# A change to a kernel

A Trainium2 kernel in raw Bass. Each change is traced through the code before it is run; then its result is given, and at the end why.

## The inputs

From the reference program:

~~~python
D_MODEL = 1024
BATCH = 1
SEQ = 1024
DEPTH = 1
SSM_D_INNER = D_MODEL
SSM_HEAD_DIM = 64
SSM_HEADS = SSM_D_INNER // SSM_HEAD_DIM
SSM_GROUPS = 4
SSM_STATE = 128
SSM_CONV = 4
SSM_CHUNK = 128
SSM_CONV_DIM = SSM_D_INNER + 2 * SSM_GROUPS * SSM_STATE
ATT_D = D_MODEL
ATT_HEAD_DIM = 64
ATT_HEADS = ATT_D // ATT_HEAD_DIM
ATT_BLOCK = 128
RMS_EPS = 1e-6
IN_SPLITS = (SSM_D_INNER, SSM_CONV_DIM, SSM_HEADS, ATT_D, ATT_D, ATT_D, ATT_HEADS, ATT_D, D_MODEL, D_MODEL)
IN_COLS = SSM_D_INNER + SSM_CONV_DIM + SSM_HEADS + 4 * ATT_D + ATT_HEADS + 2 * D_MODEL
CONV_CH = D_MODEL // 2
CONV_WIDTH = 31
DA_HEADS = 4
DA_HEAD_DIM = 64
DA_V_DIM = 2 * DA_HEAD_DIM
ATTN_W = DA_HEADS * DA_V_DIM
N_BRANCH = 2
COL_CONV = 2 * CONV_CH
COL_Q = DA_HEADS * 2 * DA_HEAD_DIM
COL_K = DA_HEADS * 2 * DA_HEAD_DIM
COL_V = ATTN_W
COL_GATE = N_BRANCH * D_MODEL
IN_COLS_2 = COL_CONV + COL_Q + COL_K + COL_V + COL_GATE
N_GROUPS = 4
EXPERTS_PER_GROUP = 8
TOP_K_IN_GROUP = 2
Q_BLOCK = 128
def setup_inputs(seed=0):
    out = dict(first_inputs(seed))
    for name, value in second_inputs(seed + 1).items():
        if name != "x":
            out[name + "_2"] = value
    return out
def setup_inputs(seed=0):
    import zlib
    import numpy as np
    out = dict(_drawn_inputs(seed))
    spreads = {}
    factors = {'conv_dw_b_2': 3.686,
     'conv_ln_b_2': 6.175,
     'q_norm_g_2': 3.197,
     'k_norm_g_2': 3.254,
     'lambda_q1_2': 3.608,
     'lambda_k1_2': 8.0,
     'b_router_group_2': 3.933,
     'b_router_expert_2': 7.66}
    for name, (base, spread) in spreads.items():
        noise = np.random.default_rng([zlib.crc32(name.encode()), seed]).standard_normal(out[name].shape)
        drawn = base * np.exp(spread * noise) if base else spread * noise
        out[name] = __import__('jax').numpy.asarray(drawn.astype(out[name].dtype))
    for name, factor in factors.items():
        out[name] = (out[name] * factor).astype(out[name].dtype)
    return out
~~~

## The kernel

This version passes the check below. Parts that the changes do not touch are left out, as marked.

~~~python
from collections import namedtuple
from contextlib import ExitStack, contextmanager, nullcontext
import concourse.bass as bass
from concourse import mybir
F32 = mybir.dt.float32
F32R = mybir.dt.float32r
BF16 = mybir.dt.bfloat16
I32 = mybir.dt.int32
U32 = mybir.dt.uint32
ACT = mybir.ActivationFunctionType
ALU = mybir.AluOpType
AX = mybir.AxisListType
P = 128
SEQ = 1024
D = 1024
TT = SEQ // P
KC = D // P
BANK = 512
# ... lines 19 to 48 left out
    def __init__(self, eng, sem, base=0):
        self.eng, self.sem, self.base, self.n = eng, sem, base, 0
# ... lines 51 to 57 left out
class Chip:
# ... lines 59 to 66 left out
        self.upto = sb("upto", [P, P])
        self.before = sb("before", [P, P])
# ... lines 69 to 106 left out
    def stage(self, within=None):
        if within is not None:
            yield within
# ... lines 110 to 121 left out
HALVES = (0, 2, 4, 6, 1, 3, 5, 7)
def cols(ap):
    return ap.rearrange("(k p) n -> p k n", p=P)
class Start:
    def __init__(self, c, ctx, src, dst, xn):
        self.c, self.nc = c, c.nc
        S = lambda n: c.sem(ctx, "st_" + n)
# ... lines 129 to 136 stand in the diff
        self.one = c.small[:, 24:25]
    def weights(self, act):
        pass
# ... lines 140 to 146 stand in the diff
def phase_start(c, st, gain_dram, src_dram, within):
    nc = c.nc
    pair = lambda ap, g: ap[:, 2 * g:2 * g + 2]
    with nullcontext(within) as (ctx, block):
        @block.sync
        def _(sp):
            rows = src_dram.rearrange("(t p) d -> p t d", p=P)
# ... lines 154 to 161 stand in the diff
                         (c.identb, 0.0), (c.maskb, 0.0), (c.maskTb, 0.0)):
                pool.memset(m[:], v).then_inc(st.filled, 1)
            pool.wait_ge(st.filled, 7)
            one = [[-1, P]]
            up = [[1, P]]
            for m in (c.ident, c.identb):
                pool.affine_select(out=m[:], in_=m[:], compare_op=ALU.not_equal, fill=1.0, base=0,
                                   pattern=one, channel_multiplier=1).then_inc(st.shaped, 1)
            pool.affine_select(out=c.upto[:], in_=c.upto[:], compare_op=ALU.is_ge, fill=0.0, base=0,
                               pattern=up, channel_multiplier=-1).then_inc(st.shaped, 1)
            pool.affine_select(out=c.before[:], in_=c.before[:], compare_op=ALU.is_gt, fill=0.0,
                               base=0, pattern=up, channel_multiplier=-1).then_inc(st.shaped, 1)
            pool.affine_select(out=c.maskb[:], in_=c.maskb[:], compare_op=ALU.is_ge, fill=NEG,
                               base=0, pattern=one, channel_multiplier=1).then_inc(st.shaped, 1)
            pool.affine_select(out=c.maskTb[:], in_=c.maskTb[:], compare_op=ALU.is_ge, fill=NEG,
# ... lines 177 to 188 stand in the diff
            nc.scalar.activation(st.one, st.one, ACT.Sqrt)
            for g in range(TT // 2):
                act.wait_ge(st.loaded[g], 16)
                for t in (2 * g, 2 * g + 1):
                    nc.scalar.activation(st.xn[:, t, :], st.src[:, t, :], ACT.Square,
                                         accum_out=st.ss[:, t:t + 1]).then_inc(st.squared, 1)
                act.wait_ge(st.meaned, g + 1)
                nc.scalar.activation(pair(st.rstd, g), pair(st.rstd, g), ACT.Sqrt).then_inc(st.rooted, 1)
        @block.vector
        def _(dve):
            V = nc.vector
            def place(t):
                for h in range(2):
                    n = 2 * t + h
                    dve.wait_ge(st.turned, n + 1)
                    V.tensor_tensor(st.dst[:, 4 * h:4 * h + 4, t * P:(t + 1) * P],
                                    c.ps[:, n % 8, :].rearrange("p (k s) -> p k s", k=4),
                                    st.gain[:, 4 * h:4 * h + 4].unsqueeze(2).to_broadcast([P, 4, P]),
                                    ALU.mult).then_inc(st.placed, 1)
            V.memset(st.one, 1.0).then_inc(st.warm, 1)
            for g in range(TT // 2):
                dve.wait_ge(st.squared, 2 * g + 2)
                V.tensor_scalar(pair(st.rstd, g), pair(st.ss, g), 1.0 / D, EPS, ALU.mult, ALU.add)\
                    .then_inc(st.meaned, 1)
# ... lines 213 to 220 stand in the diff
                    place(2 * g - 2)
                    place(2 * g - 1)
            place(TT - 2)
            place(TT - 1)
        @block.tensor
        def _(pe):
# ... lines 227 to 233 stand in the diff
                    kk = 4 * h + k
                    mm = nc.tensor.transpose(c.ps[:, n % 8, k * P:(k + 1) * P],
                                             st.xn[:, t, kk * P:(kk + 1) * P], c.ident[:])
                mm.then_inc(st.turned, 1)
def bcast(row, n):
    return row.rearrange("(a n) -> a n", a=1).to_broadcast([P, n])
TOK = D + GROUPS * STATE
class Decays:
    STEP, CHAIN, ARGS = KC, 17, 20
    TILES = 4
    def __init__(self, c, ctx, hT, tmp):
# ... lines 245 to 258 left out
        self.turned = c.sem(ctx, "dec_turned")
        self.step, self.act_step = c.sem(ctx, "dec_step"), c.sem(ctx, "dec_act")
        self.st = Steps(self.nc.vector, self.step)
    def load(self, sp, w_in, dt_bias, a_log, d_skip, fgate_b):
        n2, wv = 2 * HEADS, cols(w_in)
        with self.nc.allow_non_contiguous_dma(reason="narrow columns and broadcasts, once"):
# ... lines 265 to 270 left out
    def on_tensor(self, pe, by_act, by_vec):
# ... lines 272 to 289 left out
        mm.then_inc(self.turned, 1)
        pe.wait_ge(self.step, 2)
    def on_vector(self, n):
        V, dve, W = self.nc.vector, self.nc.vector, self.st.then_wait
# ... lines 294 to 297 left out
        if n == 0:
            dve.wait_ge(self.logits, 1)
            W(V.tensor_copy(self.sums, self.ps))
            dve.wait_ge(self.turned, 1)
# ... lines 302 to 341 left out
        V, W = self.nc.vector, self.st.then_wait
# ... lines 343 to 347 left out
class TurnedBlocks:
    BLOCKS, BY_ACT, SUMS = TOK // P, (4, 6, 8, 10), 6
    def __init__(self, c, ctx, decays, acc, tok):
# ... lines 351 to 353 left out
        self.silued, self.turned = c.sem(ctx, "xt_silued"), c.sem(ctx, "xt_turned")
# ... lines 355 to 357 left out
    def on_tensor(self, pe, evicted):
        c, nc, d = self.c, self.nc, self.decays
        for b in range(self.BLOCKS):
# ... lines 361 to 371 left out
            mm.then_inc(self.turned, 1)
# ... lines 373 to 382 left out
    def on_scalar(self, act, tapped):
        A, d = self.nc.scalar, self.decays
        for b in self.BY_ACT:
            act.wait_ge(self.turned, b + 1)
            A.activation(*self.block(b), ACT.Identity).then_inc(self.by_act, 1)
# ... lines 388 to 391 left out
    def on_vector(self, dve):
        V, d = self.nc.vector, self.decays
        for b in self.on_dve:
            dve.wait_ge(self.turned, b + 1)
# ... lines 396 to 400 left out
class ForgetSums:
    def __init__(self, c, ctx, decays, tmp):
# ... lines 403 to 405 left out
        self.turned, self.step = c.sem(ctx, "fs_turned"), c.sem(ctx, "fs_step")
        self.stored = c.sem(ctx, "fs_stored")
        self.st = Steps(self.nc.vector, self.step)
    def on_tensor(self, pe):
# ... lines 410 to 413 left out
        mm.then_inc(self.turned, 1)
        pe.wait_ge(self.step, 1)
    def on_vector(self, dve):
        dve.wait_ge(self.turned, 1)
# ... lines 418 to 420 left out
        V, W = self.nc.vector, self.st.then_wait
# ... lines 422 to 435 left out
def phase_ssd(c, d, tok, bcT, y, region):
# ... lines 437 to 454 left out
    with ExitStack() as ctx:
        S = lambda n: c.sem(ctx, "ssd_" + n)
        cleared, laid, turned, high, low = S("cleared"), S("laid"), S("turned"), S("high"), S("low")
# ... lines 458 to 477 left out
        def _(act):
            act.wait_ge(turned, 1)
            nc.scalar.activation(rows, flat(OFF), ACT.Identity).then_inc(high, 1)
# ... lines 481 to 492 left out
        def _(pe):
# ... lines 494 to 522 left out
            def within(q):
# ... lines 524 to 548 left out
            x.then_inc(turned, 1)
# ... lines 550 to 565 left out
        def _(dve):
# ... lines 567 to 579 left out
            def weigh(q):
# ... lines 581 to 585 left out
                tt(m, m, c.ps[:, CB_BANK[i % 2], g * P:(g + 1) * P].unsqueeze(1)
                   .to_broadcast([P, HPG, P]), ALU.mult).then_inc(weighted, 1)
# ... lines 588 to 624 left out
def convolve_tap(dve, x, taps, bias, src, acc, tapped):
    n = taps.shape[2]
    b, back = divmod(x, n)
    w = taps[:, b, n - 1 - back:n - back]
    if back == 0:
        ins = dve.tensor_scalar(acc[:, b, :], src[:, b, :], w, bias[:, b:b + 1], ALU.mult, ALU.add)
    else:
        ins = dve.scalar_tensor_tensor(out=acc[:, b, back:], in0=src[:, b, 0:SEQ - back], scalar=w,
# ... lines 633 to 639 stand in the diff
    wp = [c.rounded(f"{name}_w{s}", region, 4 * BANK + s * 2 * BANK, BANK) for s in range(2)]
    tp = [c.rounded(f"{name}_t{s}", region, 8 * BANK + s * 2 * SEQ, SEQ) for s in range(2)]
    steps = [(j, k) for j, job in enumerate(jobs) for k in range(job[1].shape[1])]
    NS = len(steps)
    walk = lambda j: HALVES if halfway is not None and j == len(jobs) - 1 else range(TT)
    last = [sum(j[1].shape[1] for j in jobs[:n + 1]) - 1 for n in range(len(jobs))]
    on_act = [j[2] in ("act", "act_T") for j in jobs]
    bank = lambda ap, t: ap[t] if isinstance(ap, list) else ap[:, t, :]
    before = lambda n, act: TT * sum(1 for x in on_act[:n] if x == act)
    splits = [n for n, j in enumerate(jobs) if j[2] in ("split", "split_T")]
    with c.stage(within) as (ctx, block):
        kept = {n: c.sem(ctx, f"{name}_kept{n}") for n in splits}
        halved = c.sem(ctx, f"{name}_halved")
        wload = [c.sem(ctx, f"{name}_wload{s}") for s in range(2)]
        w_high, w_low = c.sem(ctx, f"{name}_w_high"), c.sem(ctx, f"{name}_w_low")
        t_high, t_low = c.sem(ctx, f"{name}_t_high"), c.sem(ctx, f"{name}_t_low")
# ... lines 656 to 661 left out
        def store(eng, j):
            eng.wait_ge(by_vec, before(j + 1, False))
            for part, to in zip(jobs[j][3], jobs[j][5]):
# ... lines 665 to 667 left out
        def _(sp):
            if after is not None:
                after.sync(sp)
            for u in range(NS // 2):
# ... lines 672 to 674 left out
                sp.dma_start(raw[u % 2], jobs[j][1][:, k:k + 2, :]).then_inc(wload[u % 2], 16)
                if k == 4 and j - 1 in splits:
                    store(sp, j - 1)
                if fetch is not None and u in fetch:
                    fetch[u](sp)
            if at_end is not None:
                at_end(sp, kept)
            for m in splits[-1:]:
                store(sp, m)
            if within is None:
# ... lines 685 to 687 left out
        def _(pool):
            if fill is not None:
                fill(pool, by_vec, kept)
            for j, job in enumerate(jobs[:-1]):
# ... lines 692 to 697 left out
        def _(pe):
            if begin is not None:
                begin.on_tensor(pe)
            for n, (j, k) in enumerate(steps):
                if halfway is not None and n >= NS - 2:
                    break
                s = n % 2
# ... lines 705 to 710 stand in the diff
                        after.tensor(pe, t)
                    if k == 0 and j >= 1:
                        pe.wait_ge(by_act if on_act[j - 1] else by_vec,
                                   before(j - 1, on_act[j - 1]) + t + 1)
                    if jobs[j][2].endswith("_T"):
                        a = [x[:, t // 2 * P:(t // 2 + 1) * P] for x in wp[s]]
                        b = [x[:, t % 2 * BANK:(t % 2 + 1) * BANK] for x in tp[s]]
                    else:
                        a, b = [x[:, t * P:(t + 1) * P] for x in tp[s]], wp[s]
# ... lines 720 to 730 left out
            def last_steps(s, t, stop):
                a = [x[:, t // 2 * P:(t // 2 + 1) * P] for x in wp[s]]
                b = [x[:, t % 2 * BANK:(t % 2 + 1) * BANK] for x in tp[s]]
# ... lines 734 to 738 left out
            if halfway is not None:
                pe.wait_ge(w_low, NS - 1)
                pe.wait_ge(t_low, NS - 1)
                for t in HALVES[4:]:
                    last_steps(0, t, False)
                for t in HALVES[:4]:
                    last_steps(0, t, False)
                    if t == 0:
                        pe.wait_ge(w_low, NS)
                        pe.wait_ge(t_low, NS)
# ... lines 749 to 751 left out
            if end is not None:
                end.on_tensor(pe, by_act)
        @block.scalar
        def _(act):
            def high_weights(n):
                s = n % 2
                act.wait_ge(wload[n // 2 % 2], 16 * (n // 4 + 1))
                nc.scalar.activation(wp[s][0], raw[n // 2 % 2][:, n % 2, :], ACT.Identity)\
                    .then_inc(w_high, 1)
            def high_parts(n):
                j, k = steps[n]
                s = n % 2
                if n == 0 and after is not None:
                    after.weights(act)
                    high_weights(n)
                    after.scalar(act)
                if n >= 2:
                    act.wait_ge(stepped, n - 1)
                if made_by and j in made_by:
                    act.wait_ge(by_vec, before(made_by[j], False) + 2 * k + 2)
                if j in gated_by:
# ... lines 773 to 779 stand in the diff
                for m in splits:
                    if m < j and jobs[m][3] is jobs[j][3]:
                        act.wait_ge(kept[m], 32)
                for t in range(TT):
                    act.wait_ge(product, TT * j + t + 1)
                    nc.scalar.activation(jobs[j][3][0][:, t * BANK:(t + 1) * BANK], c.ps[:, t, :],
                                         ACT.Identity, scale=jobs[j][6]).then_inc(halved, 1)
            for dst, src in move:
                nc.scalar.activation(dst, src, ACT.Identity).then_inc(moved, 1)
            for n in range(NS + 1):
                if n < NS:
                    high_parts(n)
                if beside is not None:
                    beside(n, tapped, by_act)
                j = steps[n - 1][0]
                if n >= 1 and n - 1 == last[j] and on_act[j]:
                    for t in range(TT):
                        act.wait_ge(product, TT * j + t + 1)
                        nc.scalar.activation(bank(jobs[j][3], t), c.ps[:, t, :], jobs[j][4])\
# ... lines 799 to 801 left out
            if end is not None:
                end.on_scalar(act, tapped)
        @block.vector
        def _(dve):
            V = nc.vector
            def low_weights(n):
                s = n % 2
                dve.wait_ge(w_high, n + 1)
                V.tensor_tensor(wp[s][1], raw[n // 2 % 2][:, n % 2, :], wp[s][0].bitcast(F32),
                                ALU.subtract).then_inc(w_low, 1)
            def low_parts(n):
                j, k = steps[n]
# ... lines 814 to 822 stand in the diff
                begin.on_vector(dve)
            pairs = 0
            for n in range(NS + max(1, trailing)):
                if n < NS:
                    low_parts(n)
                if aside is not None:
                    aside(n, tapped, by_act, by_vec, moved)
                if n > NS or n == 0 or n - 1 != last[steps[n - 1][0]]:
                    continue
                j = steps[n - 1][0]
                kind, dst, other = jobs[j][2:5]
# ... lines 834 to 837 left out
                for x, t in enumerate(walk(j)):
# ... lines 839 to 841 left out
                    src = c.ps[:, t, :]
                    if kind in ("mul", "mul_T"):
                        y = V.tensor_tensor(bank(dst, t), src, other[:, t, :], ALU.mult)
                    elif kind == "add":
                        y = V.tensor_tensor(dst[:, t, :], src, dst[:, t, :], ALU.add)
                    elif j in splits:
                        dve.wait_ge(halved, TT * splits.index(j) + t + 1)
                        part = slice(t * BANK, (t + 1) * BANK)
                        y = V.scalar_tensor_tensor(out=dst[1][:, part], in0=src, scalar=jobs[j][6],
                                                   in1=dst[0][:, part].bitcast(F32), op0=ALU.mult,
                                                   op1=ALU.subtract)
                    elif j < len(jobs) - 1:
                        y = V.tensor_tensor(other[:, t, :], src, other[:, t, :], ALU.mult)
                    else:
                        V.tensor_tensor(other[:, t, :], src, other[:, t, :], ALU.mult)\
# ... lines 857 to 861 left out
            if end is not None:
                end.on_vector(dve)
    return Dense(product, by_act, by_vec, kept, w_low, NS, tapped, by_pool)
class GatedTurn:
    STEP, BY_ACT = 3 * KC, (1, 4, 7, 10, 12, 14)
# ... lines 867 to 871 left out
        self.ss, self.rstd = c.small[:, 0:TT * GROUPS], c.small[:, 32:32 + TT * GROUPS]
        self.gain = c.small[:, 64:64 + KC]
        S = lambda n: c.sem(ctx, "gt_" + n)
        self.loaded, self.gated, self.squared, self.meaned = (
            S("loaded"), S("gated"), S("squared"), S("meaned"))
        self.rooted, self.inverted, self.scaled = S("rooted"), S("inverted"), S("scaled")
        self.turned, self.placed, self.by_act = S("turned"), S("placed"), S("by_act")
        self.on_dve = [n for n in range(2 * TT) if n not in self.BY_ACT]
    def load(self, sp, gain):
        with self.nc.allow_non_contiguous_dma(reason="a gain vector by chunks"):
            sp.dma_start(self.gain, gain.rearrange("(k p) -> p k", p=P)).then_inc(self.loaded, 16)
# ... lines 883 to 886 left out
    def on_scalar(self, n):
# ... lines 888 to 898 left out
        elif n == 5:
            act.wait_ge(self.meaned, 1)
            act.activation(self.rstd, self.rstd, ACT.Sqrt).then_inc(self.rooted, 1)
        elif n == KC + 1:
            act.wait_ge(self.loaded, 16)
            act.wait_ge(self.forget.stored, 32)
            for m in self.BY_ACT:
                act.wait_ge(self.turned, m + 1)
# ... lines 907 to 912 left out
    def on_vector(self, n, by_act):
        V = self.nc.vector
        n -= 2 * KC
        rstd = self.rstd
# ... lines 917 to 921 left out
        elif n == 5:
            V.wait_ge(self.squared, TT * GROUPS)
            V.tensor_scalar(rstd, self.ss, GROUPS / D, EPS, ALU.mult, ALU.add).then_inc(self.meaned, 1)
        elif 6 <= n < 8:
            if n == 6:
                V.wait_ge(self.rooted, 1)
                V.reciprocal(rstd, rstd).then_inc(self.inverted, 1)
                V.wait_ge(self.inverted, 1)
# ... lines 930 to 934 left out
        elif n == KC:
            V.wait_ge(self.loaded, 16)
            V.wait_ge(self.forget.stored, 32)
            for m in self.on_dve:
                V.wait_ge(self.turned, m + 1)
                out, ps = self.group(m)
                V.tensor_tensor(out, ps, self.gain[:, m % 2 * 4:m % 2 * 4 + 4].unsqueeze(2)
                                .to_broadcast([P, 4, P]), ALU.mult).then_inc(self.placed, 1)
    def wait_placed(self, pe, n):
        if n in self.BY_ACT:
            pe.wait_ge(self.by_act, self.BY_ACT.index(n) + 1)
        else:
            pe.wait_ge(self.placed, self.on_dve.index(n) + 1)
    def on_tensor(self, pe, by_act, by_vec):
        for n in range(2 * TT):
# ... lines 950 to 959 left out
            mm.then_inc(self.turned, 1)
        pe.wait_ge(self.by_act, len(self.BY_ACT))
        pe.wait_ge(self.placed, len(self.on_dve))
# ... lines 963 to 996 left out
def phase_forget_attention(c, att, heads, sums_dram, inverse_dram, shift_dram, within, dense):
# ... lines 998 to 1023 left out
    with c.stage(within) as (ctx, block):
        S = lambda n: c.sem(ctx, "fa_" + n)
# ... lines 1026 to 1033 left out
        inverted, inverse_kept, inverse_in = S("inverted"), S("inverse_kept"), S("inverse_in")
# ... lines 1035 to 1041 left out
        def spread_inverse(sp, h):
            sp.wait_ge(inverted, h + 1)
# ... lines 1044 to 1048 left out
            sp.dma_start(rinv[h // 2 % 2][rows_of(h), :],
                         inverse_dram[h:h + 1, :].to_broadcast([HD, SEQ])).then_inc(inverse_in, 16)
        def invert(h):
            nc.vector.wait_ge(sums_in[h % 2], 16 * (h // 2 + 1))
            nc.vector.reciprocal(inv[h % 2], inv[h % 2]).then_inc(inverted, 1)
# ... lines 1054 to 1104 left out
        def _(pool):
# ... lines 1106 to 1110 left out
            for h in range(HEADS):
                for i, (g, j) in enumerate(TILES):
# ... lines 1113 to 1117 left out
                    nc.gpsimd.tensor_tensor(low[x % 4][:, 0:w], prob[x % 3][:, 0:w],
                                            f32(high[x % 4][:, 0:w]), ALU.subtract).then_inc(lowered, 1)
# ... lines 1120 to 1228 left out
        def _(act):
# ... lines 1230 to 1247 left out
            def shift_rows(h):
# ... lines 1249 to 1251 left out
                nc.scalar.activation(shift[0:TT, h % 2 * P:(h % 2 + 1) * P], c.ps[0:TT, T_BANK, 0:P],
                                     ACT.Identity).then_inc(shifted, 1)
# ... lines 1254 to 1352 left out
class MergedParts:
# ... lines 1354 to 1356 left out
        S = lambda n: c.sem(ctx, name + "_" + n)
# ... lines 1358 to 1360 left out
    def high(self, t, dense, evicted, jobs):
# ... lines 1362 to 1366 left out
        elif t == 1:
            act.wait_ge(dense.product, jobs * TT)
# ... lines 1369 to 1374 left out
    def low(self, t):
        dve = self.nc.vector
        dve.wait_ge(self.m_high, t + 1)
        dve.tensor_tensor(self.by_k(self.part[t % 2][1]), self.mv[:, :, t * P:(t + 1) * P],
                          self.by_k(self.part[t % 2][0]).bitcast(F32), ALU.subtract).then_inc(self.m_low, 1)
class NormTail:
    def __init__(self, c, product, scaled, placed, kept, store):
        self.product, self.scaled, self.placed, self.kept, self.store = product, scaled, placed, kept, store
# ... lines 1383 to 1386 left out
    def scalar(self, act):
        act.wait_ge(self.placed, 2 * TT)
    def tensor(self, pe, t):
        if t == 0:
            pe.wait_ge(self.scaled, TT)
            pe.wait_ge(self.placed, 2 * TT)
# ... lines 1393 to 1395 left out
def phase_out_norm(c, merged, w_high, w_low, x_dram, post_dram, x1, x1_dram, gain_dram, dst, tmp, within,
# ... lines 1397 to 1405 left out
    xn = [c.at(tmp, 4 * D + s * D, D) for s in range(2)]
    scaled_, post = c.at(tmp, 6 * D, D), c.at(tmp, 7 * D, D)
    ss, rstd, ss2, rstd2 = (c.small[:, 8 * n:8 * n + 8] for n in range(4))
    gain = c.small[:, 32:40]
# ... lines 1410 to 1413 left out
    with c.stage(within) as (ctx, block):
        S = lambda n: c.sem(ctx, "on_" + n)
        loaded, params = S("loaded"), S("params")
        taps_in, taps_turned, taps_taken = S("taps_in"), S("taps_turned"), S("taps_taken")
        squared, meaned, rooted, inverted = S("squared"), S("meaned"), S("rooted"), S("inverted")
        scaled, added = S("scaled"), S("added")
        squared2, meaned2, rooted2, inverted2 = S("squared2"), S("meaned2"), S("rooted2"), S("inverted2")
        ready, turned, placed = S("ready"), S("turned"), S("placed")
# ... lines 1422 to 1427 left out
        def _(sp):
# ... lines 1429 to 1431 left out
            with nc.allow_non_contiguous_dma(reason="a gain vector by chunks"):
                sp.dma_start(gain, gain_dram.rearrange("(k p) -> p k", p=P)).then_inc(params, 16)
# ... lines 1434 to 1441 left out
        def _(pe):
# ... lines 1443 to 1459 left out
            def turn(t):
                pe.wait_ge(ready, t + 1)
                for h in range(2):
                    if t:
                        pe.wait_ge(placed, 2 * t + h - 1)
# ... lines 1465 to 1470 left out
                    mm.then_inc(turned, 1)
# ... lines 1472 to 1485 left out
        def _(act):
            def first_square(t):
# ... lines 1488 to 1493 left out
                nc.scalar.activation(col(rstd, t), col(rstd, t), ACT.Sqrt).then_inc(rooted, 1)
            def second_square(t):
                act.wait_ge(added, t + 1)
                if t >= 2:
                    act.wait_ge(turned, 2 * t - 2)
# ... lines 1499 to 1502 left out
            def normalise(t):
                act.wait_ge(inverted2, t + 1)
                nc.scalar.activation(xn[t % 2], xv[:, t, :], ACT.Identity, scale=col(rstd2, t))\
                    .then_inc(ready, 1)
# ... lines 1507 to 1516 left out
        def _(dve):
            V = nc.vector
            def residual(t):
# ... lines 1520 to 1523 left out
                V.reciprocal(col(rstd, t), col(rstd, t)).then_inc(inverted, 1)
                dve.wait_ge(inverted, t + 1)
# ... lines 1526 to 1539 left out
            def place(t):
                for h in range(2):
                    dve.wait_ge(turned, 2 * t + h + 1)
                    V.tensor_tensor(dv[:, 4 * h:4 * h + 4, t * P:(t + 1) * P],
                                    c.ps[:, 6 + h, :].rearrange("p (k s) -> p k s", k=4),
                                    gain[:, 4 * h:4 * h + 4].unsqueeze(2).to_broadcast([P, 4, P]),
                                    ALU.mult).then_inc(placed, 1)
# ... lines 1547 to 1562 left out
class QKNorm:
# ... lines 1564 to 1569 left out
        self.rstd = [c.small[:, 64 * j:64 * (j + 1)] for j in range(2)]
        S = lambda n: c.sem(ctx, "qk_" + n)
        self.squared, self.summed, self.meaned = S("squared"), S("summed"), S("meaned")
        self.rooted, self.inverted, self.normed = S("rooted"), S("inverted"), S("normed")
    def on_scalar(self, n, by_act):
        act = self.nc.scalar
        for j in range(2):
# ... lines 1577 to 1585 left out
            elif m == 5:
                act.wait_ge(self.meaned, j + 1)
                act.activation(self.rstd[j], self.rstd[j], ACT.Sqrt).then_inc(self.rooted, 1)
    def on_vector(self, n):
        V = self.nc.vector
        for j in range(2):
# ... lines 1592 to 1603 left out
            elif 5 <= m < 8:
                if m == 5:
                    V.wait_ge(self.rooted, j + 1)
                    V.reciprocal(ss, ss).then_inc(self.inverted, 1)
                    V.wait_ge(self.inverted, j + 1)
                for t in ((0, 1), (2, 3, 4), (5, 6, 7))[m - 5]:
                    x = self.tok[j][:, t, :].rearrange("p (g n) -> p g n", n=DHD)
                    V.tensor_tensor(x, x, ss[:, 8 * t:8 * t + 8].unsqueeze(2)
                                    .to_broadcast([P, 8, DHD]), ALU.mult).then_inc(self.normed, 1)
# ... lines 1613 to 1615 left out
        self.gain = c.small[:, 1340:1342]
# ... lines 1617 to 1620 left out
        with self.nc.allow_non_contiguous_dma(reason="two gain vectors"):
# ... lines 1622 to 1627 left out
class DiffTail:
    def __init__(self, c, units, groups, scored, exped, placed, stored, store):
        self.c, self.units, self.groups = c, units, groups
        self.scored, self.exped, self.placed, self.stored, self.store = scored, exped, placed, stored, store
# ... lines 1632 to 1637 left out
    def tensor(self, pe, t):
        if t == 0:
            pe.wait_ge(self.exped, 2 * self.units)
            pe.wait_ge(self.placed, self.groups)
# ... lines 1642 to 1649 left out
def phase_diff_attention(c, q_tok, k_tok, lam, v, o, q_region, k_region, within, retired, dense, normed, taps):
# ... lines 1651 to 1659 left out
    gain = lam.gain
# ... lines 1661 to 1675 left out
    with c.stage(within) as (ctx, block):
        S = lambda n: c.sem(ctx, "da_" + n)
# ... lines 1678 to 1681 left out
        turned, placed = S("turned"), S("placed")
# ... lines 1683 to 1857 left out
class TurnedHeads:
    STEP = KC
# ... lines 1860 to 1864 left out
        self.rstd, self.gain = c.small[:, 0:TT * DH], c.small[:, 40:41]
        S = lambda n: c.sem(ctx, "o2_" + n)
        self.loaded, self.squared, self.summed, self.meaned = (
            S("loaded"), S("squared"), S("summed"), S("meaned"))
        self.rooted, self.inverted, self.scaled = S("rooted"), S("inverted"), S("scaled")
        self.gained, self.turned, self.placed = S("gained"), S("turned"), S("placed")
    def load(self, sp, gain):
        with self.nc.allow_non_contiguous_dma(reason="a gain vector"):
# ... lines 1873 to 1883 left out
    def on_vector(self, n):
        V = self.nc.vector
        rstd = self.rstd
# ... lines 1887 to 1898 left out
        elif 5 <= n < 8:
# ... lines 1900 to 1903 left out
            for t in ((0, 1), (2, 3, 4), (5, 6, 7))[n - 5]:
                x = self.ov[:, t, :].rearrange("p (g n) -> p g n", n=DV)
                V.tensor_tensor(x, x, rstd[:, DH * t:DH * (t + 1)].unsqueeze(2)
                                .to_broadcast([P, DH, DV]), ALU.mult).then_inc(self.scaled, 1)
        elif n == 8:
            V.wait_ge(self.gained, 1)
            for t in range(TT):
                V.wait_ge(self.turned, t + 1)
                V.tensor_scalar(self.oT[:, :, t * P:(t + 1) * P],
                                self.c.ps[:, t, :].rearrange("p (k s) -> p k s", k=DH),
                                self.gain, None, ALU.mult).then_inc(self.placed, 1)
    def on_tensor(self, pe, by_act, by_vec):
        for t in range(TT):
# ... lines 1917 to 1921 left out
            mm.then_inc(self.turned, 1)
        pe.wait_ge(self.placed, TT)
class ChannelNorm:
# ... lines 1925 to 1928 left out
        self.mean, self.rstd = mean, rstd
        self.g, self.b = c.small[:, 48:48 + self.NB], c.small[:, 56:56 + self.NB]
        S = lambda n: c.sem(ctx, "cn_" + n)
# ... lines 1932 to 1938 left out
        with self.nc.allow_non_contiguous_dma(reason="per-channel vectors by chunks"):
# ... lines 1940 to 1961 left out
    def mean_on_tensor(self, pe, by_act, by_vec):
        pe.wait_ge(by_act, 3 * TT + 2)
        pe.wait_ge(self.by_blocks, self.NB - 1)
        self.over_channels(self.rstd).then_inc(self.meaned, 1)
# ... lines 1966 to 1971 left out
    def on_scalar(self, n):
        act = self.nc.scalar
        n -= self.at
        if n == 1:
            act.wait_ge(self.meaned, 1)
            act.activation(self.mean, self.c.ps[:, 0:2, :].rearrange("p b n -> p (b n)"),
                           ACT.Identity, scale=-1.0 / CCH).then_inc(self.kept, 1)
# ... lines 1979 to 1982 left out
        elif n == 5:
            act.wait_ge(self.step, 1)
            act.activation(self.rstd, self.rstd, ACT.Sqrt).then_inc(self.rooted, 1)
# ... lines 1986 to 1991 left out
    def on_vector(self, n):
        V = self.nc.vector
# ... lines 1994 to 1999 left out
        elif n == 5:
# ... lines 2001 to 2004 left out
            V.reciprocal(self.rstd, self.rstd).then_inc(self.step, 1)
# ... lines 2006 to 2010 left out
def phase_out_route(c, merged, w_high, w_low, x1_dram, x2, gain_dram, xn_dram, keep_dram, w_group,
# ... lines 2012 to 2020 left out
    xn = [c.at(region, (2 + s) * D, D) for s in range(2)]
    row_gain = c.at(region, 6 * D, D)
    hT = c.at(region, 7 * D, D).rearrange("p (k s) -> p k s", k=KC)
    ss, rstd = c.small[:, 0:8], c.small[:, 8:16]
# ... lines 2025 to 2047 left out
    blocks, below, upto, k2 = (take(NE) for _ in range(4))
# ... lines 2049 to 2065 left out
    with c.stage(within) as (ctx, block):
        S = lambda n: c.sem(ctx, "or_" + n)
        x_in, params = [S("x_in0"), S("x_in1")], S("params")
        added, kept, stored = S("added"), S("kept"), [S("stored0"), S("stored1")]
        squared, meaned, rooted, inverted = S("squared"), S("meaned"), S("rooted"), S("inverted")
        ready, turned, placed = S("ready"), S("turned"), S("placed")
# ... lines 2072 to 2076 left out
        def _(dve):
# ... lines 2078 to 2088 left out
            def scale(t):
# ... lines 2090 to 2093 left out
                V.reciprocal(col(rstd, t), col(rstd, t)).then_inc(inverted, 1)
                dve.wait_ge(inverted, t + 1)
                if t == 0:
                    dve.wait_ge(params, 80)
                V.scalar_tensor_tensor(out=xn[t % 2], in0=xv[:, t, :], scalar=col(rstd, t),
                                       in1=row_gain, op0=ALU.mult, op1=ALU.mult).then_inc(ready, 1)
# ... lines 2100 to 2210 left out
        def _(sp):
# ... lines 2212 to 2217 left out
            sp.dma_start(row_gain, bcast(gain_dram, D)).then_inc(params, 16)
# ... lines 2219 to 2224 left out
            for t in range(TT):
                sp.wait_ge(added, t + 1)
                sp.dma_start(keep[:, t, :], xv[:, t, :]).then_inc(kept, 16)
                sp.wait_ge(ready, t + 1)
                sp.dma_start(rows[:, t, :], xn[t % 2]).then_inc(stored[t % 2], 16)
# ... lines 2230 to 2256 left out
        def _(act):
            def square(t):
                act.wait_ge(added, t + 1)
                if t >= 2:
                    act.wait_ge(turned, 2 * t - 2)
# ... lines 2262 to 2265 left out
                nc.scalar.activation(col(rstd, t), col(rstd, t), ACT.Sqrt).then_inc(rooted, 1)
            def place(t):
                if t:
                    act.wait_ge(logits, t)
                for h in range(2):
                    act.wait_ge(turned, 2 * t + h + 1)
                    nc.scalar.activation(hT[:, 4 * h:4 * h + 4, :],
                                         c.ps[:, 4 + h, :].rearrange("p (k s) -> p k s", k=4),
                                         ACT.Identity).then_inc(placed, 1)
# ... lines 2275 to 2287 left out
        def _(pe):
# ... lines 2289 to 2304 left out
            def turn(t):
                pe.wait_ge(ready, t + 1)
                for h in range(2):
                    if t:
                        pe.wait_ge(placed, 2 * t + h - 1)
# ... lines 2310 to 2315 left out
                    mm.then_inc(turned, 1)
            def logit(t):
                pe.wait_ge(placed, 2 * t + 2)
# ... lines 2319 to 2361 left out
def load_expert(sp, raw, experts, e, loaded, which=range(3)):
# ... lines 2363 to 2366 left out
def expert_programs(c, ctx, name, x_dram, y_dram, experts, raw, loaded=None, gathered=None,
# ... lines 2368 to 2394 left out
    end = steps - 1
    FIRST, LAST = (0, 0), (end, 1)
    half_of = lambda ap, h: ap.rearrange("p k n -> p (k n)")[:, h * W // 2:(h + 1) * W // 2]
    S = lambda n: c.sem(ctx, f"{name}_{n}")
# ... lines 2399 to 2583 left out
    def scalar(act):
        def hi(m):
            def f(i, s):
                b = i * ns + s
                act.wait_ge(used[m], b + 1)
                for h in range(2):
                    act.wait_ge(loaded[m][h], b * 16 + 16)
                    nc.scalar.activation(half_of(part[m][0], h), raw[m][:, h * W // 2:
                                                                        (h + 1) * W // 2],
                                         ACT.Identity).then_inc(high[m], 1)
            return f
        def hi_last():
            act.wait_ge(used[GATE], NE + 1)
            for h in range(2):
                act.wait_ge(last_loaded[h], 16)
                nc.scalar.activation(half_of(last_down[0], h), raw[GATE][:, h * W // 2:(h + 1) * W // 2],
                                     ACT.Identity).then_inc(high[DOWN], 1)
        def hi_x(i, s):
# ... lines 2602 to 2604 left out
            nc.scalar.activation(xT[s][0], flat(0, 2), ACT.Identity).then_inc(x_high, 1)
# ... lines 2606 to 2608 left out
        def hi_h(i, s):
            act.wait_ge(h_turned, i * ns + s + 1)
            nc.scalar.activation(hidT[s][0], c.ps[:, 4, :], ACT.Identity).then_inc(h_high, 1)
# ... lines 2612 to 2639 left out
    def vector(dve):
        V = nc.vector
# ... lines 2642 to 2651 left out
        def lo_last():
            for h in range(2):
                dve.wait_ge(high[DOWN], 2 * NE - 1 + h)
                V.tensor_tensor(half_of(last_down[1], h), raw[GATE][:, h * W // 2:(h + 1) * W // 2],
                                half_of(as_f32(last_down[0]), h), ALU.subtract).then_inc(low[DOWN], 1)
# ... lines 2657 to 2730 left out
def _build(nc, a, out):
    with ExitStack() as ctx:
        c = Chip(nc, ctx)
        R = lambda r: c.at(r, 0, REGION)
        zeroed = c.sem(ctx, "zeroed")
        def background(sp):
            with nc.allow_non_contiguous_dma(reason="per-channel vectors by chunks"):
# ... lines 2738 to 2751 left out
        turned = TurnedBlocks(c, ctx, decays, xbc_out, c.at(1, 0, TT * TOK))
# ... lines 2753 to 2766 left out
        def open_blocks(n, tapped, by_act):
            decays.on_scalar(n)
            b, odd = divmod(n - KC - 2, 2)
            if not odd and 0 <= b < XBC // P:
                nc.scalar.wait_ge(tapped, CONV * (b + 1))
                block = T(xbc_out, XBC // P)[:, b, :]
                nc.scalar.activation(block, block, ACT.Silu).then_inc(turned.silued, 1)
        with c.stage() as within:
            start = Start(c, within[0], R(1), R(0), R(2))
            phase_start(c, start, a["pre_norm_g"][0], a["x"][0], within)
            phase_dense(c, "xbc", [(T(R(0)), wcol(w_in, C_XBC, n), "act_T", wide(1 + n // 2, n % 2),
# ... lines 2778 to 2784 stand in the diff
        att["f"] = nc.dram_tensor("att_f", (HEADS, 2, SEQ), F32).ap()
        sums, inverse = (nc.dram_tensor(n, (HEADS, SEQ), F32).ap() for n in ("att_sums", "att_inverse"))
        shifts = nc.dram_tensor("att_shifts", (HEADS, TT, P), F32).ap()
        phase_ssd(c, decays, c.at(1, 0, TT * TOK), R(4), R(3), 5)
        with c.stage() as (alive, block):
            first, second = (alive.enter_context(ExitStack()) for _ in range(2))
            retired = [c.sem(alive, f"retired{n}") for n in range(2)]
            ctx, within = first, (first, block)
# ... lines 2793 to 2821 left out
            dense = phase_dense(c, "bs", [(T(R(0)), wcol(w_in, C_Z, n), "act", half(R(4), n), ACT.Silu)
# ... lines 2823 to 2828 left out
                        + [(T(R(0)), wcol(w_in, C_V, n), "split", staged[n % 2], None, values_at[n], 1.0)
                           for n in range(2)], 5, begin=forget, fill=fill_heads, aside=aside_turn,
                        beside=beside_turn, middle={GatedTurn.STEP: gated_turn.on_tensor},
                        fetch={1: lambda sp: gated_turn.load(sp, a["ssm_norm_g"][0]),
                               4: lambda sp: forget.store(sp, att)}, at_end=first_heads,
                        within=within)
# ... lines 2835 to 2871 left out
            dense1 = phase_dense(c, "za", [(T(R(0)), wcol(w_in, C_ZA, n), "act_T", wide(1, n), ACT.Silu)
# ... lines 2873 to 2877 left out
                        fetch={1: forgotten.sums, 2: forgotten.inverse, 2 * KC - 1: fetch_out},
                        beside=split_out, within=within, after=forgotten,
# ... lines 2880 to 2906 left out
            ctx, within = second, (second, block)
# ... lines 2908 to 2915 left out
            dense3 = phase_dense(c, "q2", [(h2, wcol(w_in, CCH, 0), "act_T", wide(0, 1), ACT.Sigmoid),
# ... lines 2917 to 2921 left out
                        within=within, after=out_normed,
                        fetch={1: out_normed.last_row_tile,
# ... lines 2924 to 2929 left out
            ctx, within = alive, (alive, block)
# ... lines 2931 to 2952 left out
            def beside_gb2(n, tapped, by_act):
# ... lines 2954 to 2957 left out
                if not odd and 0 <= k < KC:
# ... lines 2959 to 2963 left out
                    nc.scalar.activation(out2_high[k], out2_raw[k], ACT.Identity).then_inc(w2_high, 1)
            def sum_blocks(pool, by_vec, kept):
                def convolved(pool, b):
                    if b == 3:
                        pool.wait_ge(channels.convolved, 1)
                    else:
                        pool.wait_ge(blocks_done, b)
                        pool.wait_ge(heads2.placed, TT)
                channels.on_pool(convolved)
            blocks_done = c.sem(ctx, "cn_blocks_done")
            def aside_gb2(n, tapped, by_act, by_vec, moved):
# ... lines 2975 to 2986 left out
                if odd and 0 <= k < KC:
                    nc.vector.wait_ge(w2_high, k + 1)
                    nc.vector.tensor_tensor(out2_low[k], out2_raw[k], out2_high[k].bitcast(F32),
                                            ALU.subtract).then_inc(w2_low, 1)
# ... lines 2991 to 2994 left out
            dense2 = phase_dense(c, "gb2", [(h2, wcol(w_in, C2_G, 2 + n), "act_T", wide(1, n), ACT.Sigmoid)
# ... lines 2996 to 3001 left out
                        fetch={0: load_gains, 2 * KC + 1: lambda sp: fetch_out2(sp, range(KC // 2)),
# ... lines 3003 to 3005 left out
                        ready={6: channels.done, 7: channels.done}, within=within, after=differed,
                        fill=sum_blocks,
                        halfway=lambda: parts2.low(0))
            xn = nc.dram_tensor("expert_in", (SEQ, D), F32).ap()
# ... lines 3010 to 3047 left out
~~~

## The check

Each version is built for the chip and then run in the instruction-level simulator with its race detector on. The run must end, and the outputs must be finite and agree with the reference within bounds. A version can fail by a data race, a semaphore race, a deadlock, NaN or inf, wrong values, a read of memory that it has not written, or a refusal by the build. The simulator fills memory that was never written with NaN and refuses most reads of bytes that still belong to an earlier tile.

## Change 1, to the kernel above

~~~diff
--- before.py
+++ after.py
@@ -129,8 +129,8 @@
         self.loaded, self.gain_in = [S(f"loaded{g}") for g in range(TT // 2)], S("gain_in")
         self.filled, self.shaped, self.warm = S("filled"), S("shaped"), S("warm")
         self.squared, self.meaned, self.rooted = S("squared"), S("meaned"), S("rooted")
-        self.inverted, self.ready, self.ready_too = S("inverted"), S("ready"), S("ready_too")
-        self.turned, self.placed = S("turned"), S("placed")
+        self.inverted, self.ready, self.first_high = S("inverted"), S("ready"), S("first_high")
+        self.turned, self.placed, self.halved = S("turned"), S("placed"), S("halved")
         self.src, self.xn = (x.rearrange("p (t d) -> p t d", t=TT) for x in (src, xn))
         self.dst = dst.rearrange("p (k s) -> p k s", k=KC)
         self.ss, self.rstd, self.gain = c.small[:, 0:8], c.small[:, 8:16], c.small[:, 16:24]
@@ -140,7 +140,7 @@
     def sync(self, sp):
         pass
     def scalar(self, act):
-        act.wait_ge(self.placed, 2 * TT)
+        pass
     def tensor(self, pe, t):
         if t == 0:
             pe.wait_ge(self.placed, 2 * TT)
@@ -154,8 +154,10 @@
             for g in range(TT // 2):
                 sp.dma_start(st.src[:, 2 * g:2 * g + 2, :], rows[:, 2 * g:2 * g + 2, :])\
                     .then_inc(st.loaded[g], 16)
-            with nc.allow_non_contiguous_dma(reason="a gain vector by chunks"):
-                sp.dma_start(st.gain, gain_dram.rearrange("(k p) -> p k", p=P)).then_inc(st.gain_in, 16)
+                if g == 0:
+                    with nc.allow_non_contiguous_dma(reason="a gain vector by chunks"):
+                        sp.dma_start(st.gain, gain_dram.rearrange("(k p) -> p k", p=P))\
+                            .then_inc(st.gain_in, 16)
         @block.gpsimd
         def _(pool):
             for m, v in ((c.ident, 0.0), (c.ones, 1.0), (c.upto, 1.0), (c.before, 1.0),
@@ -177,12 +179,6 @@
                                base=0, pattern=[[0, 4], [1, P]], channel_multiplier=-1)\
                 .then_inc(st.shaped, 1)
             pool.wait_ge(st.shaped, 6)
-            for g in range(TT // 2):
-                t = 2 * g + 1
-                pool.wait_ge(st.inverted, g + 1)
-                nc.gpsimd.tensor_tensor(st.xn[:, t, :], st.src[:, t, :],
-                                        st.rstd[:, t:t + 1].to_broadcast([P, D]), ALU.mult)\
-                    .then_inc(st.ready_too, 1)
         @block.scalar
         def _(act):
             act.wait_ge(st.warm, 1)
@@ -213,8 +209,9 @@
                 dve.wait_ge(st.rooted, g + 1)
                 V.reciprocal(pair(st.rstd, g), pair(st.rstd, g)).then_inc(st.inverted, 1)
                 dve.wait_ge(st.inverted, g + 1)
-                V.tensor_scalar(st.xn[:, 2 * g, :], st.src[:, 2 * g, :], st.rstd[:, 2 * g:2 * g + 1],
-                                None, ALU.mult).then_inc(st.ready, 1)
+                for t in (2 * g, 2 * g + 1):
+                    V.tensor_scalar(st.xn[:, t, :], st.src[:, t, :], st.rstd[:, t:t + 1],
+                                    None, ALU.mult).then_inc(st.ready, 1)
                 if g == 0:
                     dve.wait_ge(st.gain_in, 16)
                 else:
@@ -227,7 +224,7 @@
             pe.wait_ge(st.shaped, 1)
             for n in range(2 * TT):
                 t, h = divmod(n, 2)
-                pe.wait_ge(st.ready_too if t % 2 else st.ready, t // 2 + 1)
+                pe.wait_ge(st.ready, t + 1)
                 if n >= 8:
                     pe.wait_ge(st.placed, n - 7)
                 for k in range(4):
@@ -633,7 +630,7 @@
                                        in1=acc[:, b, back:], op0=ALU.mult, op1=ALU.add)
     ins.then_inc(tapped, 1)
 def phase_dense(c, name, jobs, region, aside=None, trailing=0, move=(), made_by=None, gated_by=(),
-                fill=None, at_end=None, fetch=None, beside=None, begin=None, end=None,
+                fill=None, at_end=None, fetch=None, beside=None, begin=None, end=None, early=None,
                 middle=None, ready=None, within=None, after=None, halfway=None):
     nc = c.nc
     raw = [c.at(region, u * 2 * BANK, 2 * BANK).rearrange("p (k n) -> p k n", k=2) for u in range(2)]
@@ -705,6 +702,8 @@
                 if middle is not None and n in middle:
                     middle[n](pe, by_act, by_vec)
                 pe.wait_ge(w_low, n + 1)
+                if n == 0 and early is not None:
+                    pe.wait_ge(early.halved, 1)
                 pe.wait_ge(t_low, n + 1)
                 for t in walk(j):
                     if n == 0 and after is not None:
@@ -773,7 +772,16 @@
                     act.wait_ge(tapped, k + 1)
                 if ready is not None and j in ready:
                     act.wait_ge(ready[j], k + 1)
-                nc.scalar.activation(tp[s][0], jobs[j][0][:, k, :], ACT.Identity).then_inc(t_high, 1)
+                if n == 0 and early is not None:
+                    act.wait_ge(early.placed, TT)
+                    nc.scalar.activation(tp[s][0][:, 0:BANK], jobs[j][0][:, k, 0:BANK], ACT.Identity)\
+                        .then_inc(early.first_high, 1)
+                    act.wait_ge(early.placed, 2 * TT)
+                    nc.scalar.activation(tp[s][0][:, BANK:], jobs[j][0][:, k, BANK:], ACT.Identity)\
+                        .then_inc(t_high, 1)
+                else:
+                    nc.scalar.activation(tp[s][0], jobs[j][0][:, k, :], ACT.Identity)\
+                        .then_inc(t_high, 1)
                 if n or after is None:
                     high_weights(n)
             def high_evict(j):
@@ -814,9 +822,15 @@
                 s = n % 2
                 if n == 0 and after is not None:
                     low_weights(n)
+                rest = 0
+                if n == 0 and early is not None:
+                    rest = BANK
+                    dve.wait_ge(early.first_high, 1)
+                    V.tensor_tensor(tp[s][1][:, 0:rest], jobs[j][0][:, k, 0:rest],
+                                    tp[s][0][:, 0:rest].bitcast(F32), ALU.subtract).then_inc(early.halved, 1)
                 dve.wait_ge(t_high, n + 1)
-                V.tensor_tensor(tp[s][1], jobs[j][0][:, k, :], tp[s][0].bitcast(F32), ALU.subtract)\
-                    .then_inc(t_low, 1)
+                V.tensor_tensor(tp[s][1][:, rest:], jobs[j][0][:, k, rest:],
+                                tp[s][0][:, rest:].bitcast(F32), ALU.subtract).then_inc(t_low, 1)
                 if n or after is None:
                     low_weights(n)
             if begin is not None:
@@ -2778,7 +2792,7 @@
                                     ACT.Identity) for n in range(XBC // BANK)]
                         + [(T(R(0)), wcol(w_in, C_GS, 1), "act_T", wide(2, 1), ACT.Sigmoid)], 5,
                         aside=convolve_xbc, beside=open_blocks, middle={KC: decays.on_tensor}, end=turned,
-                        within=within, after=start, fetch={1: background})
+                        within=within, after=start, early=start, fetch={1: background})
         att = {n: nc.dram_tensor(f"att_{n}", (D, SEQ), F32).ap() for n in ("qh", "ql", "kh", "kl")}
         for n in ("vh", "vl"):
             att[n] = nc.dram_tensor(f"att_{n}", (SEQ, D), F32).ap()
~~~

### Trace

1. Hunks in order.
 - Start: `ready_too` goes; semaphores `first_high` and `halved` arrive.
 - `Start.scalar`: the ACT wait `placed >= 16` goes.
 - Gain DMA into `c.small[:, 16:24]` moves behind the first row DMA on SP.
 - Pool: four odd-tile multiplies, with waits on `inverted` and increments of `ready_too`, go.
 - DVE: both tiles of a pair are now scaled, two `ready` increments per trip.
 - PE: one wait, `ready >= t + 1`.
 - `phase_dense`: new argument `early`; PE waits `early.halved >= 1` at n = 0.
 - ACT at n = 0: the high part of `tp[0][0]` is made in columns 0:512 and 512:1024.
 - DVE at n = 0: the low part of `tp[0][1]` is split likewise.
 - The xbc call passes `early=start`.

2. Gain. SP issues row load g = 0, then the gain, then g = 1, 2, 3. `gain_in` still receives one 16. DVE waits `gain_in >= 16` at g = 0, and its first `place` is at g = 1. `loaded[g]` keeps one semaphore per DMA, so in-flight DMAs do not mix counts.

3. DVE scaling. ACT Square writes `st.xn[:, t, :]` and adds to `squared`. At g = 0 DVE waits `squared >= 2`, at g = 2 `>= 6`, at g = 3 `>= 8`, before `meaned`. ACT takes the root, DVE waits `rooted >= g + 1`, inverts, and waits `inverted >= g + 1`. It then overwrites xn tiles 2g and 2g+1. The odd tile's old value came from an ACT instruction already counted in `squared`. `st.rstd[:, t:t + 1]` is a [P, 1] SBUF scalar and legal. The source tile was loaded before ACT squared it.

4. PE counts. `ready` reaches 1, 2 at g = 0; 5, 6 at g = 2; 7, 8 at g = 3. PE needs 1 for n = 0 and 1, 2 for n = 2 and 3, 8 for n = 14 and 15. Values match tile order.

5. Could this loop deadlock? At g = 1 DVE emits ready 3 and 4, then places tiles 0 and 1, needing `turned` 1 to 4; PE reaches those with ready 2. At g = 2 it places tiles 2 and 3, needing `turned` 8, reached with ready 4. PE n = 8 waits `placed >= 1` and n = 15 waits `placed >= 8`, which g = 2 supplies. The final places need `turned` 16 and ready 8 is already given. ACT's squares never wait on `placed`. No cycle.

6. First half of the operand. `place(t)` writes both k halves of columns t*128 onward. `placed >= 8` covers tiles 0 to 3, hence columns 0:512 for every k. ACT reads `jobs[0][0][:, 0, 0:512]`, exactly those. For 512:1024 it waits 16. Removing the wait in `Start.scalar` leaves no earlier read of `dst` on ACT: `high_weights(0)` reads raw weights only.

7. Splits at n = 0. ACT gives `first_high` 1, then `t_high` 1. DVE waits both before the matching subtracts, giving `halved` 1 and `t_low` 1. For n > 0 `rest` is 0 and the slice is the full tile. PE waits `w_low`, `halved` and `t_low`, so both DVE writes are counted. Do the operands overlap? Slices 0:512 and 512:1024 are disjoint. At n = 2 ACT rewrites `tp[0]` after `stepped >= 1`, which follows PE and therefore both DVE reads. The `halved` in `phase_dense` is a separate local object and does not collide.

8. PSUM. PE calls `after.tensor(pe, t)`, and t = 0 waits `placed >= 16` before the first matmul. The DVE reads of banks 0 to 7 are complete.

9. Output regions. Jobs evict through `wide(1 + n//2, ...)`, over the former `src` and `xn`. ACT's evictions wait `product`, after PE, which waited ready 8. The DVE source reads, including the new odd tiles, and PE xn reads precede them.

10. Waits lost with the Pool block. Before, Pool ran `pool.wait_ge(st.shaped, 6)` and only then incremented `ready_too`, which PE awaited from tile 1. So PE was ordered behind all six `affine_select`s: ident, identb, upto, before, maskb, maskTb. Now PE's only printed wait on Pool in `phase_start` is `pe.wait_ge(st.shaped, 1)`, covering ident. The memset of `ones` is covered by `filled >= 7` before that increment. `c.upto` is third and `c.before` fourth in the series, and neither is covered.

11. Does anything restore this order? DVE and ACT wait on nothing from Pool in `phase_start`. `ready` comes from DVE, whose chain is `squared`, `rooted`, `inverted`. `decays` is built before `start` and takes only `c`, `ctx`, `hT`, `tmp`; it holds no `shaped`. The xbc call has no `fill`, and its Pool body is partly left out. The final `shaped >= 6` wait orders Pool with itself alone.

12. Who reads the triangles on PE in this stage? `middle={KC: decays.on_tensor}` and `end=turned` run here, without a stage boundary after `phase_start`. `TurnedBlocks` has `SUMS = 6` and holds `decays`; running sums along the sequence on PE may use a [P, P] triangle such as `upto`. The bodies are left out, so the read is an inference. If present, Pool's write to `upto` and PE's read have no semaphore path. The Trainium skill's architecture overview says engines run in parallel and synchronize only through semaphores, so elapsed time gives no order.

13. Neighbours. ident stays covered for the start transposes. maskb and maskTb belong to later stages. The net growth is one semaphore; the total cannot be formed from the printed lines.

14. Weighing. The half-and-half handover and DVE loop close in steps 3 to 9, with the riskiest new access, ACT's early read of columns 0:512, closed by `act.wait_ge(early.placed, TT)`. The open exposure is the order lost with `ready_too`: a PE read of `c.upto` in decay sums would be unordered with Pool's select. Timing would probably still give right values, so a race report would come first. The forecast is a data race, with real doubt because the reading line is not printed.

Verdict before the run: it fails with a data race (chance of passing: 42 in 100).

### Result

The version failed with a data race.

~~~text
RaceCondition: Single-core race (core 0)
READ(upto) without proper synchronization with prior op WRITE(upto) which is Pool instruction #15, but this READ is only synchronized with Pool instructions through #13.
Prior Instruction I-73 :  PL TensorScalarAffineSelect out=[dt.float32@upto_set:[[128, 128], [1, 128]]] in=[R[Pool_zero], dt.float32@upto_set:[[128, 128], [1, 128]]] base=0 pattern=[[1, 128]] channel_multiplier=-1 compare_op=AluOpType.is_ge fill_value=nan  update:S[st_shaped]++1
Current Instruction I-1464 :  PE Matmult wait:S[dec_step]>=17 out=[dt.float32@ps_set+3072:[[4096, 128], [1, 128]]] in=[dt.float32@small_set+768:[[1600, 128], [1, 128]], dt.float32@upto_set:[[128, 128], [1, 128]]] start_tensor_calc=True stop_tensor_calc=True tile_size=(128, 128) tile_position=(0, 0) 
~~~

## Trying a fix

Step 10 found this fault: the PE `Matmult` I-1464 reads `upto`, written by Pool #15, while `st.shaped >= 1` reaches only #13. PE needs `st.shaped >= 6` from tile 1 on, where `ready_too` gave that order; this also covers `before`, `identb` and both masks.

~~~diff
--- before.py
+++ after.py
@@ -226,4 +226,6 @@
                 t, h = divmod(n, 2)
                 pe.wait_ge(st.ready, t + 1)
+                if n == 2:
+                    pe.wait_ge(st.shaped, 6)
                 if n >= 8:
                     pe.wait_ge(st.placed, n - 7)
~~~

Pool makes exactly six `shaped` increments and none waits on PE, so the new wait ends and closes no cycle. It stands ahead of `turned` 3, so later PE reads, and DVE and ACT work behind `placed >= 8`, follow every select. The failing read came far behind the n = 0 handover, which speaks for the rest of the change. What remains is a second fault hidden in left-out lines after I-1464; that risk is small. Chance of passing: 91 in 100.

The patched version passed the check.

The run confirms that the race is gone and no second fault shows in the simulator; it was not run on a chip. The patch cures the fault, though "needs `st.shaped >= 6` from tile 1 on" is too strong: `c.upto` is the third select, so 3 covers the failing read, and a wait in `Start.tensor` at `t == 0` would also serve for it. Whether later reads of `c.before` and the masks need the full 6 rests on left-out lines.

## Why change 1 failed

The rule is in the Trainium skill's architecture overview: engines synchronize only through semaphores. Before the change, Pool raised `ready_too` only after `pool.wait_ge(st.shaped, 6)`, and that protected PE's later reads. A chip therefore has no guarantee in the failing version either. Pool's selects stand early in its program, but nothing makes PE's read wait for the third one. The failing version was not run on a chip.

The trace in hindsight. The forecast was right, and by the right cause. Step 10 decided it, and step 11 closed the other printed routes.

The counts of steps 4 to 6 hold on recount: `ready` runs 1 to 8, `turned` to 16, and `placed` 8 covers tiles 0 to 3.

Step 12 rested on left-out bodies for the PE read of a triangle, and the message settles that doubt. Step 13's placing of the masks in later stages rests on names. Step 14's remark that values would probably stay right was not run. The patched version keeps the early read of columns 0:512 that steps 6 and 7 closed, which the simulator accepted.

To carry over. When work is moved off an engine and its semaphore wait goes too, list everything that engine had waited for or finished before the increment, setup tables included, and check that each later reader, on the waiting engine or on an engine ordered behind it, still has a path to those writes.
